# A change to a kernel

A Trainium2 kernel in raw Bass. Each change is traced through the code before it is run; then its result is given, and at the end why.

## The inputs

From the reference program:

~~~python
D_MODEL = 1024
BATCH = 1
SEQ = 512
DEPTH = 1
DEC_BATCH = 8
DEC_SEQ = 8
PAST_LEN = 256
PAGE_SIZE = 128
HEAD_DIM = 64
CONV_DIM = 512
CONV_WIDTH = 3
DIL_PAIRS = ((128, 1), (512, 4), (2048, 16))
DIL_GROUP_HEADS = 4
DIL_HEADS = DIL_GROUP_HEADS * len(DIL_PAIRS)
DIL_DIM = DIL_HEADS * HEAD_DIM
DIL_OUT_DIM = DIL_GROUP_HEADS * HEAD_DIM
DIL_BLOCK = 128
NSA_HEADS = 8
NSA_KV_HEADS = 2
NSA_GROUP = NSA_HEADS // NSA_KV_HEADS
NSA_Q_DIM = NSA_HEADS * HEAD_DIM
NSA_KV_DIM = NSA_KV_HEADS * HEAD_DIM
CMP_BLOCK = 32
CMP_STRIDE = 16
CMP_HIDDEN = 128
SEL_BLOCK = 64
SEL_TOPK = 16
SEL_FORCE = 1000.0
SEL_QCHUNK = 64
NSA_WINDOW = 512
WIN_BLOCK = 128
REL_BUCKETS = 32
REL_MAX_DIST = 2048
N_BIAS_HEADS = DIL_HEADS + NSA_HEADS
N_EXPERTS = 16
N_EXPERT_GROUPS = 4
EXPERTS_PER_GROUP = N_EXPERTS // N_EXPERT_GROUPS
TOP_K = 2
D_EXPERT = 512
MOE_BLOCK = 128
PLE_DIM = 256
DEEPNORM_ALPHA = (2 * DEPTH) ** 0.25
DEEPNORM_BETA = (8 * DEPTH) ** -0.25
LN_EPS = 1e-5
NEG = -1e30
~~~

The reference program's inputs, by name, type and shape:

~~~text
x_prompt: float32 [1, 512, 1024]
x_sample: float32 [8, 8, 1024]
state_conv: float32 [1, 8, 2, 512]
cache_dil_w128: float32 [1, 8, 128, 2, 4, 64]
cache_dil_w512: float32 [1, 8, 256, 2, 4, 64]
cache_dil_w2048: float32 [1, 8, 256, 2, 4, 64]
cache_nsa_win: float32 [1, 8, 256, 2, 2, 64]
cache_nsa_kv: float32 [1, 20, 128, 4, 2, 64]
page_table: int32 [8, 2]
p_prompt: float32 [1, 1, 512, 256]
p_sample: float32 [1, 8, 8, 256]
w_in: float32 [1, 1024, 8216]
conv_w: float32 [1, 3, 512]
cmp_pos: float32 [1, 2, 32, 64]
cmp_w1: float32 [1, 2, 2048, 128]
cmp_w2: float32 [1, 2, 128, 64]
w_branch_conv: float32 [1, 512, 1024]
w_branch_dil: float32 [1, 256, 1024]
w_branch_nsa: float32 [1, 512, 1024]
w_out: float32 [1, 1024, 1024]
ln1_g: float32 [1, 1024]
ln1_b: float32 [1, 1024]
ln2_g: float32 [1, 1024]
ln2_b: float32 [1, 1024]
router_w: float32 [1024, 16]
router_b: float32 [16]
expert_w_gate: float32 [1, 16, 1024, 512]
expert_w_up: float32 [1, 16, 1024, 512]
expert_w_down: float32 [1, 16, 512, 1024]
ple_w_gate: float32 [1, 1024, 1024]
ple_w_proj: float32 [1, 256, 1024]
rel_bias: float32 [32, 20]
~~~

## The kernel

This version passes the check below. Parts that the changes do not touch are left out, as marked.

~~~python
from contextlib import ExitStack
import numpy as np
import concourse.bass as bass
from concourse import mybir
F32 = mybir.dt.float32
I32 = mybir.dt.int32
U32 = mybir.dt.uint32
ALU = mybir.AluOpType
ACT = mybir.ActivationFunctionType
AX_X = mybir.AxisListType.X
P = 128
D = 1024
KC = D // P
# ... lines 14 to 19 left out
QT = SEQ // P
# ... lines 21 to 58 left out
    for kind, (step, reach) in enumerate([(1, 511), (1, 128), (4, 512), (16, 2048)]):
# ... lines 60 to 120 left out
    if kind in ("dil_q", "nsa_q"):
        return a % 2 == 1
    return kind in ACT_EMPTIES
def owners(tasks, by_act):
    done, out = [0, 0], []
    for kind, a in tasks:
# ... lines 127 to 141 left out
    kind, _, qt = unit
# ... lines 143 to 173 left out
N_EARLY = 4 * KC
# ... lines 175 to 210 left out
def fill_plan():
    fills = []
    for step in range(N_PAIRS + 1):
        fills += [("pair", v, f) for part in range(3) for v in turned_pairs(step) for f in pair_part(v, part)]
    for kind, a, b in SAMPLE_STEPS:
# ... lines 216 to 224 left out
PAIR_FILLS = [x for x in FILLS if x[0] == "pair"]
TILE_ORDER = [QT] + list(range(QT))
PLACE = {i: x for x, i in enumerate(TILE_ORDER)}
def later_tasks():
    t = []
    t += [("gate", (0, b)) for b in (1, 2)]
    for c in range(KC):
        if c + 1 < KC:
            t += [("gate", (c + 1, b)) for b in (1, 2)]
        t += [("branch", (c, b)) for b in (1, 2)]
    for x, i in enumerate(TILE_ORDER):
        t += [("mix", i)]
        if x:
            t += [("x1_T", (TILE_ORDER[x - 1], h)) for h in range(2)]
    first, final = TILE_ORDER[0], TILE_ORDER[-1]
    t += [("p_T", first), ("ple_gate", first), ("ple_proj", first)]
    t += [("x1_T", (final, h)) for h in range(2)] + [("router", 0)]
    t += [("p_T", i) for i in TILE_ORDER[1:]] + [("affinity", 0)]
    for i in TILE_ORDER[1:]:
# ... lines 244 to 253 stand in the diff
def weight_order():
    order = []
    for few in SETS:
        experts = list(dict.fromkeys(r for p in few for r in pass_owners(p)))
        order += [(r, j) for j in range(3) for r in experts]
    return order
WEIGHTS = weight_order()
WEIGHT_AT = {w: n for n, w in enumerate(WEIGHTS)}
NEXT_SET = {few: after for few, after in zip(SETS, SETS[1:] + ((),))}
# ... lines 263 to 269 stand in the diff
    at = {}
    for n, t in enumerate(proj):
        at[t] = n
    later = later_tasks()
    l_owner, l_act, l_dve = owners(later, later_by_act)
    lat = {t: n for n, t in enumerate(later)}
    fill_at = {f: n for n, f in enumerate(FILLS)}
    f_owner, f_act, f_dve = owners([(k, (w, f)) for k, w, f in FILLS], lambda k, a: k in ("pair", "probs") or (k == "keys" and a[1] % 2 == 1))
    ring_at = {f: n for n, f in enumerate(PAIR_FILLS)}
    def group_of(kind, a):
        if kind == "rows":
            return 4 + a[0], 0
# ... lines 282 to 284 left out
    for n, (kind, a) in enumerate(proj):
        if kind in FEATURE or kind == "rows":
            group_done[group_of(kind, a)[0]] = n + 1
    ctx = ExitStack()
    with ctx:
        arena = ctx.enter_context(nc.sbuf_tensor("arena", [P, 53200], F32))
        ps = ctx.enter_context(nc.psum_tensor("ps", [P, 8, 512], F32))
        def sem(name):
            return ctx.enter_context(nc.semaphore(name))
        def sems(name, n):
            return [sem(f"{name}{i}") for i in range(n)]
        def view(off, *shape):
            n = int(np.prod(shape))
            flat = arena[:, off:off + n]
            if len(shape) == 1:
                return flat
            names = "abcde"[:len(shape)]
            sizes = {c: s for c, s in zip(names, shape)}
            return flat.rearrange(f"p ({' '.join(names)}) -> p {' '.join(names)}", **sizes)
        def dram(name, shape, dt=F32):
            return nc.dram_tensor(name, shape, dt, kind="Internal").ap()
        xT = view(0, KC, TOK)
# ... lines 307 to 318 left out
        xtok = view(38904, NT, D)
# ... lines 320 to 351 left out
        early_gate = [view(30712 + 1536 * i, KC, P) for i in range(2)]
        early_conv = [view(31736 + 1536 * i, 4, P) for i in range(2)]
        gate_w = [view(o, KC, 2, 256) for o in (4608, 8704, 26616, 30712)]
        w_nsa = view(38904, 4, D)
        w_dil = view(43000, 2, D)
        sig = [view(50688 + 576 * i, TOK) for i in range(2)]
        gated = view(45048, TOK)
        mT = view(14976, KC, TOK)
        w_out = view(4608, KC, D)
        res = view(46720, NT, D)
        x1T = view(42112, KC, TOK)
        ln = view(38016, 4, D)
        ple_w = view(20480, KC, D)
        ple_p = view(28672, 2, D)
        p_tok = view(30720, NT, 256)
        pT = view(32000, 2, TOK)
        router_parts = view(33152, TOK)
        ple_sig = [view(33728 + 1024 * i, D) for i in range(2)]
        group_score = view(37744, NT, 4)
        group_hot = view(37764, NT, 4)
        pair_sums = view(37784, NT, 4, 6)
        ahead = view(35776, N_EXP, N_EXP)
        e_count, e_key, e_place, e_four, e_twelve, e_room, e_base, e_shift = (view(36032 + 16 * i, N_EXP) for i in range(8))
        e_seat, e_top = view(36160, N_EXP), view(36176, 1)
# ... lines 376 to 386 stand in the diff
        before = view(51968, P)
        ones = view(52096, P)
        ramp = view(52224, 52)
        unseen = view(52280, QT, PROMPT_CMP)
        conv_w = view(52404, 4, 3)
        token_f = view(52416, NT)
        rel = view(52424, 20)
        nsa_gate = view(52444, NT, 24)
        gate_s = view(52564, 4, 3)
        router_w = view(52576, KC, 16)
        router_wide = view(52576, KC * 16 + 16)
        pick = view(53100, 16)
# ... lines 399 to 418 left out
        x1_d = dram("x1_d", [TOK, D])
        list_d = dram("list_d", [P * N_BLOCK, 1], I32)
        y_d = dram("y_d", [N_BLOCK * P, D])
# ... lines 422 to 463 left out
        later_filled = sem("later_filled")
        act_later, dve_later = sem("act_later"), sem("dve_later")
# ... lines 466 to 474 left out
        xg_in = sems("xg_in", 2)
        x_turned, gated_done, up_done, h_turned, down_done = (sem(s) for s in
            ("x_turned", "gated_done", "up_done", "h_turned", "down_done"))
        act_x, dve_x, silu_done, h_ready, hT_ready = (sem(s) for s in ("act_x", "dve_x", "silu_done", "h_ready", "hT_ready"))
        half_down = sem("half_down")
        act_y, dve_y, y_stored = sem("act_y"), sem("dve_y"), sems("y_stored", 2)
        over = {name: sem("over_" + name) for name in
                ("w", "x", "x_turned", "act_x", "dve_x", "gated", "up", "silu", "h", "h_turned", "hT", "down",
# ... lines 483 to 487 left out
        def bank(n, b):
            return ps[:, 2 * (n % 4) + b, :]
        def pair(n):
            return ps[:, 2 * (n % 4):2 * (n % 4) + 2, :]
# ... lines 492 to 501 left out
        def product_parts(n, i, rows):
            if i < QT:
                return [(rows.rearrange("p (h c) -> p h c", h=2), pair(n))]
# ... lines 505 to 517 left out
        def weights_of(kind, a):
            g, col = group_of(kind, a)
            w = GROUPS[g][1]
            slot = wslot[g % WSLOTS][:, 0:KC * w].rearrange("p (k c) -> p k c", k=KC)
# ... lines 522 to 553 left out
        def pair_turned(v):
            return fill_at["pair", v, len(pair_fills(v)) - 1] + 1
        def pair_added(v):
            return ring_at["pair", v, len(pair_fills(v)) - 1] + 1
        def turn_bank(f):
            return ps[:, 4 + f % 2, :]
# ... lines 560 to 569 left out
        def later_emptied(eng, *task):
            wait_emptied(eng, l_owner, lat[task], act_later, dve_later)
# ... lines 572 to 574 left out
        def copy_rows(eng, n, a):
            c, i = a
            m, w, dst = token_rows(i), GROUPS[4 + c][1], (768, 0, 384)[c]
            for h in range(1 if i < QT else 2):
# ... lines 579 to 581 left out
                last = nc.scalar.copy(out, src) if p_owner[n][0] else nc.vector.tensor_copy(out, src)
# ... lines 583 to 591 left out
        def _(sp):
            for i in range(NT):
                sp.dma_start(xtok[0:token_rows(i), i, :], x_rows(i)).then_inc(x_in[i], 16)
                if i == 0:
                    sp.dma_start(ident, C["c_ident"]).then_inc(const_in, 16)
            def load_group(g):
# ... lines 598 to 600 left out
                dst = wslot[g % WSLOTS][:, 0:KC * w].rearrange("p (k c) -> p k c", k=KC)
# ... lines 602 to 612 left out
            for h, signal in ((0, first_in), (1, w_in[0])):
                sp.dma_start(wslot[0][:, 0:KC * w].rearrange("p (k c) -> p k c", k=KC)[:, :, w // 2 * h:w // 2 * (h + 1)],
# ... lines 615 to 711 left out
            for kind, a, b in SAMPLE_STEPS:
                if kind == "early" and a % 4 == 3 and a // 4 + 2 < KC:
# ... lines 714 to 720 left out
            def load_gates(cc):
                for b in range(2):
                    c0 = MERGE0 + D * (b + 1) + 256 * cc
# ... lines 724 to 737 left out
            sp.wait_ge(later_filled, lat["gate", (3, 2)] + 1)
            sp.dma_start(w_out, A["w_out"][0].rearrange("(k p) c -> p k c", p=P)).then_inc(w_out_in, 16)
            sp.wait_ge(later_filled, lat["branch", (KC - 1, 2)] + 1)
            later_emptied(sp, "branch", (KC - 1, 2))
            for i in TILE_ORDER:
# ... lines 743 to 755 left out
            for n, (r, j) in enumerate(WEIGHTS):
                if n == 0:
                    sp.wait_ge(later_filled, lat["mix", TILE_ORDER[-1]] + 1)
                if n == 5:
                    sp.wait_ge(later_filled, lat["ple_gate", TILE_ORDER[-1]] + 1)
                if n == 7:
                    sp.wait_ge(later_filled, len(later))
                    sp.wait_ge(act_later, l_act)
                    sp.wait_ge(dve_later, l_dve)
# ... lines 765 to 772 left out
            with sp.If(most > 0):
                sp.wait_ge(down_done, N_PASS)
                with sp.Fori(1, N_MORE + 1) as b:
                    sp.wait_ge(over["down"], b)
                    for j, name in enumerate(names):
                        src = A[name][0][bass.ds((b + N_EXP - 1) % N_EXP, 1)].rearrange("o (p k) c -> p (o k) c", p=P)
                        sp.dma_start(ring_w[j].rearrange("p (k c) -> p k c", k=src.shape[1]), src).then_inc(over["w"], 16)
# ... lines 780 to 785 left out
        def _(pe):
# ... lines 787 to 799 left out
            for n, (kind, a) in enumerate(proj):
# ... lines 801 to 807 left out
                if kind == "x_T":
# ... lines 809 to 811 left out
                    for k in range(4):
                        mm = nc.tensor.transpose(bank(n, 0)[:, k * m:(k + 1) * m],
                                                 xtok[0:m, i, (4 * h + k) * P:(4 * h + k + 1) * P], ident[0:m, 0:m])
# ... lines 815 to 820 left out
                elif kind == "state_T":
                    pe.wait_ge(early_in, 16 * 8)
                    for c in range(4):
                        mm = nc.tensor.transpose(bank(n, 0)[:, 19 * c:19 * c + 19], state_tok[0:19, c * P:(c + 1) * P],
                                                 ident[0:19, 0:19])
                elif kind == "pos_T":
                    mm = nc.tensor.transpose(bank(n, 0)[:, 0:64], pos_tok[0:64], ident[0:64, 0:64])
                elif kind in FEATURE:
# ... lines 829 to 831 left out
                    mm = feature_major(n, weights_of(kind, a), KC, xT)
                elif kind == "rows":
# ... lines 834 to 836 left out
                    slot = wslot[(4 + c) % WSLOTS][:, 0:KC * w].rearrange("p (k c) -> p k c", k=KC)
                    if i < QT:
                        for k in range(KC):
                            mm = nc.tensor.matmul(bank(n, 0)[0:m, 0:w], xT[:, k, i * P:i * P + m], slot[:, k, :],
                                                  start=(k == 0), stop=(k == KC - 1))
                    else:
                        mm = two_halves(n, i, lambda k: xT[:, k], lambda k, h: slot[:, k, w // 2 * h:w // 2 * (h + 1)], KC)
                elif kind == "u_T":
                    pe.wait_ge(u_ready, 1)
                    for c in range(4):
                        mm = nc.tensor.transpose(bank(n, 0)[0:18, c * P:(c + 1) * P], u_last[:, c, :], ident)
                elif kind == "win_k_T":
                    for i in range(NT):
                        proj_emptied(pe, "rows", (0, i))
                    for i in range(NT):
                        m = token_rows(i)
                        dst = bank(n, 0)[:, i * P:(i + 1) * P] if i < QT else bank(n, 1)[:, 0:m]
                        mm = nc.tensor.transpose(dst, vtok[0:m, i, WIN_K:WIN_K + P], ident[0:m, 0:m])
                elif kind == "page_T":
                    pe.wait_ge(page_in[a % 2], 32 * (a // 2 + 1))
                    for kv in range(2):
                        for g in range(2):
                            mm = nc.tensor.transpose(bank(n, 0)[:, (2 * kv + g) * P:(2 * kv + g + 1) * P],
                                                     pages[a % 2][:, g, kv * P:(kv + 1) * P], ident)
                elif kind == "k_rows":
                    proj_emptied(pe, *(("dil_k", a) if a < 6 else ("cmp", (2, 0, 1)[a - 6])))
                    for i in range(NT):
# ... lines 864 to 866 left out
                        mm = nc.tensor.transpose(dst, src[:, i * P:i * P + m], ident)
# ... lines 868 to 898 left out
            def pair_scores(v, first, end):
                kind, h, qt = PAIRS_P[v]
                widths = segments(PAIRS_P[v])
                for x in range(first, end):
# ... lines 903 to 914 left out
                    nc.tensor.matmul(ps[:, n % 4, 0:w], query, keys, start=True, stop=True).then_inc(pair_scored, 1)
            def pair_turn(v, f):
                n = fill_at["pair", v, f]
# ... lines 918 to 921 left out
                for x, (s, a, w) in enumerate(part):
                    pe.wait_ge(pair_scaled, pair_steps(v) + (2 if joint else 2 * s + 2))
                    for r in range(2):
                        mm = nc.tensor.transpose(turn_bank(n)[0:w, (2 * x + r) * P:(2 * x + r + 1) * P],
                                                 pair_seg(v, r, s, a, w), ident)
                mm.then_inc(turned, 1)
            def pair_sums(v, f):
                kind, h, qt = PAIRS_P[v]
                fill_emptied(pe, "pair", v, f)
                if f == 0 and v >= 2:
                    pe.wait_ge(pair_out, v - 1)
                dst = ps[:, 6 + v % 2, :]
                fills = pair_fills(v)
                part = ring[ring_at["pair", v, f] % RING]
# ... lines 936 to 959 left out
            def scores(u):
# ... lines 961 to 967 left out
                for s, w in enumerate(widths):
# ... lines 969 to 971 left out
                    dst = ps[:, seg % 2, :]
# ... lines 973 to 988 left out
            def turn(u):
                pe.wait_ge(scaled, u + 1)
                tiles = key_tiles(UNITS[u])
                for f in range((len(tiles) + 3) // 4):
# ... lines 993 to 995 left out
                    for x, (s, a, w) in enumerate(tiles[4 * f:4 * f + 4]):
                        mm = nc.tensor.transpose(turn_bank(n)[0:w, x * P:(x + 1) * P],
                                                 probs_of(u, s, a, w), ident)
                    mm.then_inc(turned, 1)
            def turn_keys(n, b):
                pe.wait_ge(k_in[n % 2], 96 * (n // 2 + 1))
                keys = k_cache[n % 2]
                for f in (2 * b, 2 * b + 1):
# ... lines 1004 to 1011 left out
                    for x, c in enumerate(cols):
                        mm = nc.tensor.transpose(turn_bank(m)[:, x * P:(x + 1) * P], keys[:, c:c + P], ident)
                    mm.then_inc(turned, 1)
            def sums(u):
# ... lines 1016 to 1020 left out
                dst = ps[:, 6 + u % 2, :]
# ... lines 1022 to 1053 left out
            def turn_sums(u):
# ... lines 1055 to 1057 left out
                for pr in range(2 if UNITS[u][0] == "sdil" else 1):
                    mm = nc.tensor.transpose(turn_bank(m)[:, pr * P:(pr + 1) * P], sum_rows[u % 2][:, pr * P:(pr + 1) * P], ident)
                mm.then_inc(turned, 1)
            def early_product(x):
                c, branch, b = x // 4, x % 4 // 2, x % 2
                dst = ps[:, 2 + b, 0:HALF]
# ... lines 1064 to 1066 left out
                else:
# ... lines 1068 to 1070 left out
                    lhs, rhs, chunks = early_gate[c % 2], xT, KC
# ... lines 1072 to 1114 left out
            pe.wait_ge(early_dve, 2 * KC)
            pe.wait_ge(out_read, len(UNITS))
            pe.wait_ge(dve_turned, f_dve)
            for n, (kind, a) in enumerate(later):
                if n >= 4:
                    wait_emptied(pe, l_owner, n - 4, act_later, dve_later)
                if kind == "gate":
# ... lines 1122 to 1124 left out
                    mm = feature_major(n, lambda k: w[:, k, b - 1, c % 2 * P:(c % 2 + 1) * P], KC, xT)
# ... lines 1126 to 1130 left out
                elif kind == "mix":
                    pe.wait_ge(w_out_in, 16)
                    if PLACE[a] == 0:
                        later_emptied(pe, "branch", (KC - 1, 2))
                    mm = two_halves(n, a, lambda k: mT[:, k], lambda k, h: w_out[:, k, 512 * h:512 * h + 512], KC)
                elif kind == "x1_T":
# ... lines 1137 to 1139 left out
                    for k in range(4):
                        mm = nc.tensor.transpose(bank(n, 0)[:, k * m:(k + 1) * m],
                                                 res[0:m, i, (4 * h + k) * P:(4 * h + k + 1) * P], ident[0:m, 0:m])
                elif kind == "router":
                    pe.wait_ge(late_in, 96)
                    for i in range(NT):
                        for h in range(2):
                            later_emptied(pe, "x1_T", (i, h))
                    for h in range(2):
                        for k in range(KC):
# ... lines 1150 to 1152 left out
                elif kind == "affinity":
                    later_emptied(pe, "router", 0)
# ... lines 1155 to 1157 left out
                                              start=True, stop=True)
                elif kind == "p_T":
                    pe.wait_ge(ple_in, 80)
                    m = token_rows(a)
                    for k in range(2):
                        mm = nc.tensor.transpose(bank(n, 0)[:, k * m:(k + 1) * m], p_tok[0:m, a, k * P:(k + 1) * P],
                                                 ident[0:m, 0:m])
                elif kind in ("ple_gate", "ple_proj"):
                    gate = kind == "ple_gate"
                    if gate:
                        for h in range(2):
                            later_emptied(pe, "x1_T", (a, h))
                    else:
# ... lines 1171 to 1176 stand in the diff
                        for x in range(i + 1):
                            mm = nc.tensor.matmul(bank(n, 0)[:, 16 * i:16 * i + 16], before if x == i else ones,
                                                  routing(5)[:, x, :], start=(x == 0), stop=(x == i))
# ... lines 1180 to 1191 stand in the diff
                if len(set(owners_p)) == 1:
                    return [(owners_p[0], slice(0, P))]
                if owners_p[0] == owners_p[1] and owners_p[2] == owners_p[3]:
                    return [(owners_p[2 * x], slice(64 * x, 64 * x + 64)) for x in range(2)]
                return [(r, slice(32 * x, 32 * x + 32)) for x, r in enumerate(owners_p)]
            def weights_ready(p, j):
                for r in dict.fromkeys(pass_owners(p)):
                    n = WEIGHT_AT[r, j]
                    pe.wait_ge(ew_in[n % WRING], 16 * (n // WRING + 1))
            def matrix(r, j):
                return ring_w[WEIGHT_AT[r, j] % WRING].rearrange("p (k c) -> p k c", k=4 if j == 2 else KC)
            def up_product(p, j):
                for k in range(KC):
                    for r, rows in shares(p):
                        mm = nc.tensor.matmul(ps[rows, up_bank(p, j), :], xgT[p % 3][:, k, rows], matrix(r, j)[:, k, :],
                                              start=(k == 0), stop=(k == KC - 1))
                return mm
            def down_product(p):
                for h in range(2):
# ... lines 1211 to 1241 stand in the diff
                if x >= 0:
                    q, was = UP_ORDER[x]
# ... lines 1244 to 1251 stand in the diff
                weights_ready(p, 1)
                bank_read(p, 1)
                up_product(p, 1).then_inc(up_done, 1)
            def down(p):
                pe.wait_ge(hT_ready, p + 1)
                weights_ready(p, 2)
                down_product(p)
            def turn_hidden(p):
                pe.wait_ge(h_ready, p + 1)
# ... lines 1261 to 1272 stand in the diff
                    if p > few[0]:
                        turn_hidden(p - 1)
                for x, p in enumerate(few):
                    if x < len(after):
                        next_rows(after[x])
                    down(p)
                    if x == 0:
                        turn_hidden(few[-1])
                for p in after[len(few):]:
                    next_rows(p)
            most = pe.value_load(count_i[0:1, :], min_val=0, max_val=TOK)
            with pe.If(most > 0):
                pe.wait_ge(act_y, N_PASS)
                pe.wait_ge(dve_y, N_PASS)
                pe.nop().then_inc(over["down"], 1)
                with pe.Fori(1, N_MORE + 1) as b:
                    pe.wait_ge(over["x"], 16 * b)
                    turn_x(xg[0]).then_inc(over["x_turned"], 1)
                    pe.wait_ge(over["act_x"], b)
                    pe.wait_ge(over["dve_x"], b)
                    pe.wait_ge(over["w"], 48 * b)
                    more_up(0).then_inc(over["gated"], 1)
                    more_up(1).then_inc(over["up"], 1)
                    pe.wait_ge(over["h"], b)
                    turn_h(silu[0]).then_inc(over["h_turned"], 1)
                    pe.wait_ge(over["hT"], b)
                    more_down().then_inc(over["down"], 1)
                pe.wait_ge(over["act_y"], N_MORE)
                pe.wait_ge(over["dve_y"], N_MORE)
            pe.wait_ge(act_y, N_PASS)
            pe.wait_ge(dve_y, N_PASS)
            pe.wait_ge(dve_later, l_dve)
            def residual(i):
                m = token_rows(i)
                for h in range(2):
                    nc.tensor.matmul(bank(i, h)[0:m, :], ident[0:m, 0:m], res[0:m, i, 512 * h:512 * h + 512],
# ... lines 1309 to 1324 left out
        def _(act):
            link = chained(act, act_chain)
            for n, (kind, a) in enumerate(proj):
# ... lines 1328 to 1331 left out
                if kind == "x_T":
# ... lines 1333 to 1335 left out
                    last = nc.scalar.copy(xT[:, 4 * h:4 * h + 4, i * P:i * P + m], src)
                elif kind == "conv_c":
                    last = nc.scalar.copy(halves(conv_tmp[:, a]), pair(n)[:, :, 0:HALF])
                elif kind == "u_T":
                    last = nc.scalar.copy(u_rows[0:18], bank(n, 0)[0:18, :])
                elif kind == "cmp":
# ... lines 1342 to 1344 left out
                    link(nc.scalar.copy(halves(cmp_rows[:, a]), pair(n)[:, :, 0:HALF]))
                    for dst, src in pair_pieces(a, 0, cmp_rows[:, a, 0:SEQ]):
                        last = nc.scalar.copy(dst, src)
# ... lines 1348 to 1351 left out
                elif kind in ("dil_q", "nsa_q"):
                    c = a + (6 if kind == "nsa_q" else 0)
                    last = nc.scalar.mul(halves(qT[:, c]), pair(n)[:, :, 0:HALF], -SCALE)
                elif kind == "dil_k":
                    last = nc.scalar.copy(halves(kT[:, a]), pair(n)[:, :, 0:HALF])
                elif kind == "hidden":
# ... lines 1358 to 1366 left out
                    for g in range(2):
                        c0 = (NCMP + 1) * g
                        b = gelu_b[:, 2 * a + g:2 * a + g + 1]
                        link(nc.scalar.copy(b, bank(n, 0)[:, c0 + NCMP:c0 + NCMP + 1]))
# ... lines 1371 to 1386 left out
            def take_pair(v, f):
                part = pair_fills(v)[f]
                n, x = fill_at["pair", v, f], ring_at["pair", v, f]
# ... lines 1390 to 1393 left out
                nc.scalar.copy(ring[x % RING][0:w, 0:wide, :],
# ... lines 1395 to 1399 left out
            def take_keys(n, f):
# ... lines 1401 to 1403 left out
                nc.scalar.copy(dst, turn_bank(m)[:, 0:2 * dst.shape[2]].rearrange("p (r c) -> p r c", r=2)).then_inc(act_turned, 1)
# ... lines 1405 to 1417 left out
            def take_turned(u):
                tiles = key_tiles(UNITS[u])
                for f in range((len(tiles) + 3) // 4):
# ... lines 1421 to 1426 left out
                    while x < len(part):
# ... lines 1428 to 1431 left out
                        last = nc.scalar.copy(probsT[u % 2][0:w, 4 * f + x:4 * f + y, :],
# ... lines 1433 to 1460 left out
            def early_gate_taken(x):
                c, b = x // 4, x % 2
                act.wait_ge(early_filled, x + 1)
                nc.scalar.activation(mT[:, c, b * HALF:(b + 1) * HALF], ps[:, 2 + b, 0:HALF], ACT.Sigmoid).then_inc(early_act, 1)
# ... lines 1465 to 1477 left out
            def root(i):
                act.wait_ge(var_ready, i + 1)
                m = token_rows(TILE_ORDER[i] if i < NT else i - NT)
                nc.scalar.activation(lnsd[0:m, 1:2], lnsd[0:m, 0:1], ACT.Sqrt).then_inc(sqrt_ready, 1)
            for n, (kind, a) in enumerate(later):
# ... lines 1483 to 1487 left out
                act.wait_ge(later_filled, n + 1)
                if kind == "gate":
                    c, b = a
                    x = 2 * c + b - 1
                    if x >= 2:
                        act.wait_ge(dve_later, l_owner[lat["branch", (c - 1, b)]][1])
                    last = nc.scalar.activation(halves(sig[x % 2]), pair(n)[:, :, 0:HALF], ACT.Sigmoid)
                elif kind == "x1_T":
                    i, h = a
                    m = token_rows(i)
                    src = bank(n, 0)[:, 0:4 * m].rearrange("p (k t) -> p k t", k=4)
                    last = nc.scalar.copy(x1T[:, 4 * h:4 * h + 4, i * P:i * P + m], src)
# ... lines 1500 to 1505 stand in the diff
                    act.wait_ge(route_zeroed, 1)
                    src = bank(n, 0)[:, 0:16 * NT].rearrange("p (i e) -> p i e", e=16)
                    nc.scalar.activation(routing(0)[:, 0:QT, :], src[:, 0:QT, :], ACT.Sigmoid)
                    last = nc.scalar.activation(routing(0)[0:NS, QT, :], src[0:NS, QT, :], ACT.Sigmoid)
                elif kind == "ple_gate":
                    x = PLACE[a]
                    if x >= 2:
                        act.wait_ge(dve_later, l_owner[lat["ple_proj", TILE_ORDER[x - 2]]][1])
                    for out, product in product_parts(n, a, ple_sig[x % 2]):
# ... lines 1515 to 1529 stand in the diff
                    act.wait_ge(gated_done, p + 1)
                    if p >= 3:
                        act.wait_ge(h_turned, p - 2)
                    nc.scalar.activation(silu[p % 3], ps[:, up_bank(p, 0), :], ACT.Silu).then_inc(silu_done, 1)
                    if p == 0:
                        next_rows(1)
                for x, p in enumerate(few):
                    if x < len(after):
                        next_rows(after[x])
                    act.wait_ge(half_down, p + 1)
                    if p >= 2:
                        act.wait_ge(y_stored[p % 2], 16 * (p // 2))
                    take_y(p % 2).then_inc(act_y, 1)
                for p in after[len(few):]:
                    next_rows(p)
            most = act.value_load(count_i[0:1, :], min_val=0, max_val=TOK)
            with act.If(most > 0):
                with act.Fori(1, N_MORE + 1) as b:
# ... lines 1548 to 1554 stand in the diff
                root(NT + i)
                act.wait_ge(rstd_ready, i + 1)
                m = token_rows(i)
                nc.scalar.activation(res[0:m, i, :].rearrange("p (h c) -> p h c", h=2), pair(i)[0:m], ACT.Identity,
                                     bias=lnsd[0:m, 3:4], scale=lnsd[0:m, 2:3])\
                  .then_inc(normalized, 1)
        @block.vector
        def _(dve):
            link = chained(dve, dve_chain)
            v = nc.vector
            for c in range(4):
                ins = v.memset(uext_flat[:, c, 0:2], 0.0)
            ins.then_inc(zeroed, 1)
            dve.wait_ge(zeroed, 1)
            link(v.memset(ones, 1.0))
            for n, (kind, a) in enumerate(proj):
# ... lines 1571 to 1578 left out
                elif kind == "bias_row":
                    for t in range(4):
                        last = v.tensor_scalar(bias_rows[32 * t:32 * t + 20, :].rearrange("p (h c) -> p h c", h=2),
                                               pair(n)[32 * t:32 * t + 20, :, 0:320], -1.0, None, ALU.mult)
# ... lines 1583 to 1587 left out
                elif kind == "conv_h":
# ... lines 1589 to 1599 left out
                    if a == 3:
                        dve.engine_nop().then_inc(u_ready, 1)
# ... lines 1602 to 1616 left out
                elif kind == "conv_b":
                    if a == 0:
                        dve.wait_ge(dve_emptied, p_owner[at["conv_h", 3]][1])
                    last = v.tensor_tensor(halves(yconvT[:, a]), pair(n)[:, :, 0:HALF], halves(conv_tmp[:, a]), ALU.mult)
# ... lines 1621 to 1624 left out
                elif kind == "cmp":
                    last = v.tensor_copy(halves(kT[:, 6]), pair(n)[:, :, 0:HALF])
# ... lines 1627 to 1636 left out
                elif kind in ("dil_q", "nsa_q"):
                    c = a + (6 if kind == "nsa_q" else 0)
                    last = v.tensor_scalar(halves(qT[:, c]), pair(n)[:, :, 0:HALF], -SCALE, None, ALU.mult)
# ... lines 1640 to 1646 left out
                elif kind == "cmp_v":
                    if a == 0:
                        last = v.tensor_copy(vcp[0:PROMPT_CMP], bank(n, 0)[0:PROMPT_CMP, 0:P])
                    else:
                        last = v.tensor_copy(vcs[0:SAMPLE_CMP].rearrange("p (h s) c -> p h (s c)", h=2), pair(n)[0:SAMPLE_CMP])
# ... lines 1652 to 1658 left out
            def pair_biased(v, s):
# ... lines 1660 to 1663 left out
                for r in range(2):
# ... lines 1665 to 1667 left out
                    nc.vector.tensor_tensor_reduce(v_out, ps[:, n % 4, 0:w], pair_table(v, r, s, w), 1.0, CLAMP,
# ... lines 1669 to 1684 left out
            def scale_segment(v, s):
                _, h, qt = PAIRS_P[v]
                scale = pair_stat[v % 2][2]
                for r in range(2):
                    gate = nsa_gate[:, qt, 8 * s + 4 * r + h:8 * s + 4 * r + h + 1]
                    seg = pair_seg(v, r, s, 0, segments(PAIRS_P[v])[s])
                    nc.vector.tensor_scalar(seg, seg, scale[:, r, s:s + 1], gate, ALU.mult, ALU.mult).then_inc(pair_scaled, 1)
            def take_pair_sums(v):
# ... lines 1693 to 1695 left out
                nc.vector.tensor_copy(dst[:, h, qt * P:(qt + 1) * P], ps[:, 6 + v % 2, 0:P]).then_inc(pair_out, 1)
# ... lines 1697 to 1701 left out
            def early_gated(x):
# ... lines 1703 to 1705 left out
                v.tensor_tensor(part, part, ps[:, 2 + b, 0:HALF], ALU.mult).then_inc(early_dve, 1)
# ... lines 1707 to 1712 left out
            def biased_scores(u):
# ... lines 1714 to 1717 left out
                for s, w in enumerate(segments(UNITS[u])):
                    dve.wait_ge(scored, 3 * u + s + 1)
                    ins = v.tensor_tensor_reduce(probs_of(u, s, 0, w), ps[:, (3 * u + s) % 2, 0:w],
# ... lines 1721 to 1740 left out
            def take_sums(u):
                kind, h, qt = UNITS[u]
                dve.wait_ge(summed, u + 1)
                src = ps[:, 6 + u % 2, :]
# ... lines 1745 to 1833 left out
            def choose_experts():
                aff, score, masked, first, second, both, tmp = (routing(k) for k in range(7))
                later_emptied(dve, "affinity", 0)
# ... lines 1837 to 1867 left out
            def place_tokens(n):
# ... lines 1869 to 1913 left out
                dve.engine_nop().then_inc(indices_ready, 1)
                return v.memset(e_top, 0.0)
            branches = 0
            for n, (kind, a) in enumerate(later):
# ... lines 1918 to 1921 left out
                dve.wait_ge(later_filled, n + 1)
                if kind == "branch":
                    c, b = a
                    later_emptied(dve, "gate", a)
                    src, g = pair(n)[:, :, 0:HALF], halves(sig[branches % 2])
# ... lines 1927 to 1929 left out
                elif kind == "mix":
                    m = token_rows(a)
                    x = res[:, a, :]
                    if PLACE[a] == 0:
                        link(v.memset(routing(0), 1.0))
                        dve.engine_nop().then_inc(route_zeroed, 1)
# ... lines 1936 to 1938 left out
                    ins.then_inc(dve_later, 1)
                    wait_emptied(dve, l_owner, n, act_later, dve_later)
# ... lines 1941 to 1944 left out
                elif kind == "x1_T":
# ... lines 1946 to 1949 left out
                elif kind == "ple_proj":
                    m = token_rows(a)
                    later_emptied(dve, "ple_gate", a)
                    for g, product in product_parts(n, a, ple_sig[PLACE[a] % 2]):
                        ins = v.tensor_tensor(g, g, product, ALU.mult)
                    link(ins)
                    dve.wait_ge(x1_stored[a], 16)
                    for h in range(2):
                        dve.wait_ge(later_filled, lat["x1_T", (a, h)] + 1)
                    last = v.scalar_tensor_tensor(out=res[0:m, a, :], in0=res[0:m, a, :], scalar=ALPHA,
                                                  in1=ple_sig[PLACE[a] % 2][0:m], op0=ALU.mult, op1=ALU.add)
                elif kind == "rank":
# ... lines 1962 to 1972 stand in the diff
                    dve.wait_ge(up_done, p - 2)
                take_x(p % 3).then_inc(dve_x, 1)
            def hidden_rows(p):
                dve.wait_ge(up_done, p + 1)
                dve.wait_ge(silu_done, p + 1)
                v.tensor_tensor(silu[p % 3], silu[p % 3], ps[:, up_bank(p, 1), :], ALU.mult).then_inc(h_ready, 1)
            def turned_hidden(p):
                dve.wait_ge(h_turned, p + 1)
# ... lines 1981 to 1987 stand in the diff
                    next_rows(1)
                if not after:
                    for j in range(2):
                        for i in range(NT):
                            last = v.tensor_scalar(gate_diag[:, j, i, :], ident, gates2[:, j, i:i + 1], None, ALU.mult)
                    last.then_inc(diag_ready, 1)
                for p in few:
                    hidden_rows(p)
                    if p > few[0]:
                        turned_hidden(p - 1)
                for x, p in enumerate(few):
                    if x < len(after):
                        next_rows(after[x])
                    dve.wait_ge(down_done, p + 1)
                    if p >= 2:
                        dve.wait_ge(y_stored[p % 2], 16 * (p // 2))
                    take_y(p % 2).then_inc(dve_y, 1)
                    if x == 0:
                        turned_hidden(few[-1])
                for p in after[len(few):]:
                    next_rows(p)
            most = dve.value_load(count_i[0:1, :], min_val=0, max_val=TOK)
            with dve.If(most > 0):
                with dve.Fori(1, N_MORE + 1) as b:
                    dve.wait_ge(over["x_turned"], b)
# ... lines 2013 to 2019 stand in the diff
                    take_y(0).then_inc(over["dve_y"], 1)
            def gain(i):
                x = res[0:token_rows(i), i, :]
                dve.wait_ge(normalized, i + 1)
                link(v.tensor_tensor(x, x, ln[0:token_rows(i), 2, :], ALU.mult))
                v.tensor_tensor(x, x, ln[0:token_rows(i), 3, :], ALU.add).then_inc(combined, 1)
            for i in range(NT):
                m = token_rows(i)
                dve.wait_ge(weighed, i + 1)
                row_statistics(i, [bank(i, h) for h in range(2)])
                if i:
                    gain(i - 1)
# ... lines 2032 to 2037 left out
        def _(pool):
# ... lines 2039 to 2111 left out
            for i in TILE_ORDER:
# ... lines 2113 to 2117 left out
            for j in range(2):
                for i in range(NT):
                    m = token_rows(i)
                    pool.indirect_dma_start(list_d, bass.IndirectOffsetOnAxis(ap=dst_i[0:m, j, i:i + 1], axis=0),
                                            token[0:m, i:i + 1], None).then_inc(listed, 16)
            pool.wait_ge(listed, 160)
            by_block = list_d.bitcast(U32).rearrange("(b p) o -> p (b o)", p=P)
            pool.dma_start(block_tok[:, 0:N_PASS], by_block[:, 0:N_PASS], allow_slow_non_contiguous=True).then_inc(list_in, 16)
            pool.wait_ge(list_in, 16)
            for i in range(NT):
                pool.wait_ge(x1_stored[i], 16)
            def gather(p):
                pool.indirect_dma_start(xg[p % 2], None, x1_d, bass.IndirectOffsetOnAxis(ap=block_tok[:, p:p + 1], axis=0))\
                    .then_inc(xg_in[p % 2], 16)
            gather(0)
            gather(1)
            for p in (2, 3):
                pool.wait_ge(x_turned, p - 1)
                gather(p)
            def gather_behind(q):
                if q + 2 < N_PASS:
                    pool.wait_ge(x_turned, q + 1)
                    gather(q + 2)
            for few in SETS:
                after = NEXT_SET[few]
                for x, p in enumerate(few):
                    if x < len(after):
                        gather_behind(after[x])
                    pool.wait_ge(act_y, p + 1)
                    pool.wait_ge(dve_y, p + 1)
                    pool.dma_start(y_d[p * P:(p + 1) * P, :], y_exp[p % 2]).then_inc(y_stored[p % 2], 16)
                for p in after[len(few):]:
                    gather_behind(p)
            def all_stored():
                pool.wait_ge(y_stored[0], 16 * N_PASS // 2)
# ... lines 2153 to 2161 left out
            with pool.If(most > 0):
# ... lines 2163 to 2165 left out
                with pool.Fori(1, N_MORE + 1) as b:
                    pool.wait_ge(over["down"], b)
                    last = nc.gpsimd.tensor_copy(zeros_i[:, 0:1].bitcast(U32), block_tok[:, bass.ds(b + N_PASS - 1, 1)])
                    last.then_inc(over["list"], 1)
                    pool.wait_ge(over["list"], b)
                    spare = zeros_i[:, 1:2].bitcast(F32)
                    nc.gpsimd.tensor_tensor(spare, spare, spare, ALU.add)
                    pool.indirect_dma_start(xg[0], None, x1_d, bass.IndirectOffsetOnAxis(ap=zeros_i[:, 0:1].bitcast(U32), axis=0))\
                        .then_inc(over["x"], 16)
                    pool.wait_ge(over["act_y"], b)
                    pool.wait_ge(over["dve_y"], b)
                    pool.dma_start(y_d[bass.ds((b + N_PASS - 1) * P, P), :], y_exp[0]).then_inc(over["stored"], 16)
                    pool.wait_ge(over["stored"], 16 * b)
# ... lines 2179 to 2185 left out
OUTPUTS = [
    ("y_prompt", (1, SEQ, D)), ("y_sample", (NSEQ, TNEW, D)),
# ... lines 2188 to 2212 left out
~~~

## The check

Each version is built for the chip and then run in the instruction-level simulator with its race detector on. The run must end, and the outputs must be finite and agree with the reference within bounds. A version can fail by a data race, a semaphore race, a deadlock, NaN or inf, wrong values, a read of memory that it has not written, or a refusal by the build. The simulator fills memory that was never written with NaN and refuses most reads of bytes that still belong to an earlier tile. The race detector takes semaphore waits and drains, with what follows from them, as order. Queue order serves between TensorE's matmuls and transposes, except in the row-tile case below; on another engine it does not order a compute instruction's write after an earlier compute instruction's read, whatever the distance. It also counts as data races, when nothing orders them, two engines on one PSUM bank and 32-partition quadrant, reads included; two matmuls from different row tiles of one tiling mode into one bank and quadrant; and two Pool instructions in which different Q7 cores both read or both write the same 16 partitions, the cores being counted from each operand's start partition. A wait on an engine's compute instruction covers its earlier compute instructions. Most reads of SBUF or PSUM bytes last written under another tensor's name are refused, padding included.

## Change 1, to the kernel above

~~~diff
--- before.py
+++ after.py
@@ -244,10 +244,12 @@
         t += [("ple_gate", i)]
         if i == TILE_ORDER[1]:
             t += [("rank", 0)]
+        if i == TILE_ORDER[-1]:
+            t += [("xg_T", 0)]
         t += [("ple_proj", i)]
     return t
 def later_by_act(kind, a):
-    return kind in ("gate", "ple_gate", "router", "affinity", "p_T") or (kind == "x1_T" and a[1] == 1)
+    return kind in ("gate", "ple_gate", "router", "affinity", "p_T", "xg_T") or (kind == "x1_T" and a[1] == 1)
 def pass_owners(p):
     return OWNER[4 * p:4 * p + 4]
 SETS = ((0, 1), (2, 3, 4), (5, 6, 7), (8, 9), (10, 11))
@@ -263,7 +265,8 @@
 LAST_PASS = {r: p for p in range(N_PASS) for r in pass_owners(p)}
 UP_ORDER = [(p, j) for few in SETS for j in range(2) for p in few]
 def up_bank(p, j):
-    return 2 + UP_ORDER.index((p, j)) % 2
+    return 4 + UP_ORDER.index((p, j)) % 2
+Y_BANKS = (7, 0)
 def kernel_body(nc, A, C, O):
     proj = projection_tasks()
     p_owner, p_act, p_dve = owners(proj, emptied_by_act)
@@ -376,11 +379,11 @@
         def routing(k):
             return view(36864 + 80 * k, NT, 16)
         ring_w = [view(4096 * i, 4096) for i in range(WRING)]
-        xgT = [view(32768 + 1024 * i, KC, P) for i in range(3)]
+        xgT = [view(42112 + 1024 * i, KC, P) for i in range(3)]
         silu = [view(35840 + D_EXP * i, D_EXP) for i in range(3)]
         xg = [view(38016 + 1024 * i, D) for i in range(2)]
-        hT = [view(42112 + 512 * i, 4, P) for i in range(2)]
-        y_exp = [view(43136 + 1024 * i, D) for i in range(2)]
+        hT = [view(32768 + 512 * i, 4, P) for i in range(2)]
+        y_exp = [view(33792 + 1024 * i, D) for i in range(2)]
         picked = [[view(12288 + 2048 * i + 1024 * j, D) for j in range(2)] for i in range(NT)]
         gate_diag = view(45184, 2, NT, P)
         ident = view(51840, P)
@@ -1171,6 +1174,11 @@
                         later_emptied(pe, "p_T", a)
                     lhs, w, chunks = (x1T, ple_w, KC) if gate else (pT, ple_p, 2)
                     mm = two_halves(n, a, lambda k: lhs[:, k], lambda k, h: w[:, k, 512 * h:512 * h + 512], chunks)
+                elif kind == "xg_T":
+                    pe.wait_ge(xg_in[0], 16)
+                    columns = xg[0].rearrange("t (p k) -> t k p", k=KC)
+                    for k in range(KC):
+                        mm = nc.tensor.transpose(bank(n, k // 4)[:, k % 4 * P:(k % 4 + 1) * P], columns[:, k], ident)
                 elif kind == "rank":
                     pe.wait_ge(chosen, 1)
                     for i in range(NT):
@@ -1180,12 +1188,10 @@
                     for i in range(NT):
                         mm = nc.tensor.matmul(bank(n, 1)[:, 0:16], ones, routing(5)[:, i, :], start=(i == 0), stop=(i == NT - 1))
                 mm.then_inc(later_filled, 1)
-            pe.wait_ge(act_later, l_act)
-            pe.wait_ge(dve_later, l_dve)
             def turn_x(rows):
                 columns = rows.rearrange("t (p k) -> t k p", k=KC)
                 for k in range(KC):
-                    mm = nc.tensor.transpose(ps[:, k // 4, k % 4 * P:(k % 4 + 1) * P], columns[:, k], ident)
+                    mm = nc.tensor.transpose(ps[:, 2 + k // 4, k % 4 * P:(k % 4 + 1) * P], columns[:, k], ident)
                 return mm
             def shares(p):
                 owners_p = pass_owners(p)
@@ -1211,31 +1217,30 @@
                     pe.wait_ge((act_y, dve_y)[h], p)
                     for k in range(4):
                         for r, rows in shares(p):
-                            mm = nc.tensor.matmul(ps[rows, 5 + h, :], hT[p % 2][:, k, rows],
+                            mm = nc.tensor.matmul(ps[rows, Y_BANKS[h], :], hT[p % 2][:, k, rows],
                                                   matrix(r, 2)[:, k, 512 * h:512 * h + 512], start=(k == 0), stop=(k == 3))
                     mm.then_inc((half_down, down_done)[h], 1)
             def more_up(j):
                 w = ring_w[j].rearrange("p (k c) -> p k c", k=KC)
                 for k in range(KC):
-                    mm = nc.tensor.matmul(ps[:, 2 + j, :], xgT[0][:, k, :], w[:, k, :], start=(k == 0), stop=(k == KC - 1))
+                    mm = nc.tensor.matmul(ps[:, 4 + j, :], xgT[0][:, k, :], w[:, k, :], start=(k == 0), stop=(k == KC - 1))
                 return mm
             def more_down():
                 w = ring_w[2].rearrange("p (k c) -> p k c", k=4)
                 for h in range(2):
                     for k in range(4):
-                        mm = nc.tensor.matmul(ps[:, 5 + h, :], hT[0][:, k, :], w[:, k, 512 * h:512 * h + 512],
+                        mm = nc.tensor.matmul(ps[:, Y_BANKS[h], :], hT[0][:, k, :], w[:, k, 512 * h:512 * h + 512],
                                               start=(k == 0), stop=(k == 3))
                 return mm
             def turn_h(rows):
                 columns = rows.rearrange("t (p k) -> t k p", k=4)
                 for k in range(4):
-                    mm = nc.tensor.transpose(ps[:, 4, k * P:(k + 1) * P], columns[:, k], ident)
+                    mm = nc.tensor.transpose(ps[:, 6, k * P:(k + 1) * P], columns[:, k], ident)
                 return mm
             def next_rows(p):
                 pe.wait_ge(xg_in[p % 2], 16 * (p // 2 + 1))
-                if p:
-                    pe.wait_ge(act_x, p)
-                    pe.wait_ge(dve_x, p)
+                pe.wait_ge(act_x, p)
+                pe.wait_ge(dve_x, p)
                 turn_x(xg[p % 2]).then_inc(x_turned, 1)
             def bank_read(p, j):
                 x = UP_ORDER.index((p, j)) - 2
@@ -1244,8 +1249,12 @@
                     pe.wait_ge((silu_done, h_ready)[was], q + 1)
             def gated(p):
                 weights_ready(p, 0)
-                pe.wait_ge(act_x, p + 1)
-                pe.wait_ge(dve_x, p + 1)
+                if p:
+                    pe.wait_ge(act_x, p + 1)
+                    pe.wait_ge(dve_x, p + 1)
+                else:
+                    later_emptied(pe, "xg_T", 0)
+                    later_emptied(pe, "ple_proj", TILE_ORDER[-2])
                 bank_read(p, 0)
                 up_product(p, 0).then_inc(gated_done, 1)
             def up(p):
@@ -1261,12 +1270,14 @@
                 if p:
                     pe.wait_ge(hT_ready, p)
                 turn_h(silu[p % 3]).then_inc(h_turned, 1)
-            next_rows(0)
+            pe.nop().then_inc(x_turned, 1)
             for few in SETS:
                 after = NEXT_SET[few]
                 for p in few:
                     gated(p)
                     if p == 0:
+                        pe.wait_ge(act_later, l_act)
+                        pe.wait_ge(dve_later, l_dve)
                         next_rows(1)
                 for p in few:
                     up(p)
@@ -1500,6 +1511,8 @@
                 elif kind == "p_T":
                     m = token_rows(a)
                     last = nc.scalar.copy(pT[:, :, a * P:a * P + m], bank(n, 0)[:, 0:2 * m].rearrange("p (k t) -> p k t", k=2))
+                elif kind == "xg_T":
+                    last = nc.scalar.copy(xgT[0].rearrange("p k t -> p (k t)"), pair(n).rearrange("p h c -> p (h c)"))
                 elif kind == "router":
                     last = nc.scalar.copy(halves(router_parts), pair(n)[:, :, 0:HALF])
                 elif kind == "affinity":
@@ -1515,15 +1528,15 @@
                         last = nc.scalar.activation(out, product, ACT.Sigmoid)
                 last.then_inc(act_later, 1)
             def take_x(s):
-                return nc.scalar.copy(xgT[s][:, 0:4, :], ps[:, 0, :].rearrange("p (k t) -> p k t", k=4))
+                return nc.scalar.copy(xgT[s][:, 0:4, :], ps[:, 2, :].rearrange("p (k t) -> p k t", k=4))
             def take_y(s):
-                return nc.scalar.copy(y_exp[s][:, 0:512], ps[:, 5, :])
+                return nc.scalar.copy(y_exp[s][:, 0:512], ps[:, Y_BANKS[0], :])
             def next_rows(p):
                 act.wait_ge(x_turned, p + 1)
                 if p >= 3:
                     act.wait_ge(up_done, p - 2)
                 take_x(p % 3).then_inc(act_x, 1)
-            next_rows(0)
+            act.nop().then_inc(act_x, 1)
             for few in SETS:
                 after = NEXT_SET[few]
                 for p in few:
@@ -1548,7 +1561,7 @@
                     act.wait_ge(over["x_turned"], b)
                     take_x(0).then_inc(over["act_x"], 1)
                     act.wait_ge(over["gated"], b)
-                    nc.scalar.activation(silu[0], ps[:, 2, :], ACT.Silu).then_inc(over["silu"], 1)
+                    nc.scalar.activation(silu[0], ps[:, 4, :], ACT.Silu).then_inc(over["silu"], 1)
                     act.wait_ge(over["down"], b + 1)
                     take_y(0).then_inc(over["act_y"], 1)
             for i in range(NT):
@@ -1962,11 +1975,11 @@
                     last = place_tokens(n)
                 last.then_inc(dve_later, 1)
             def take_x(s):
-                return v.tensor_copy(xgT[s][:, 4:8, :], ps[:, 1, :].rearrange("p (k t) -> p k t", k=4))
+                return v.tensor_copy(xgT[s][:, 4:8, :], ps[:, 3, :].rearrange("p (k t) -> p k t", k=4))
             def take_hT(s):
-                return v.tensor_copy(hT[s], ps[:, 4, :].rearrange("p (k t) -> p k t", k=4))
+                return v.tensor_copy(hT[s], ps[:, 6, :].rearrange("p (k t) -> p k t", k=4))
             def take_y(s):
-                return v.tensor_copy(y_exp[s][:, 512:1024], ps[:, 6, :])
+                return v.tensor_copy(y_exp[s][:, 512:1024], ps[:, Y_BANKS[1], :])
             def next_rows(p):
                 dve.wait_ge(x_turned, p + 1)
                 if p >= 3:
@@ -1981,7 +1994,7 @@
                 if p >= 2:
                     dve.wait_ge(down_done, p - 1)
                 take_hT(p % 2).then_inc(hT_ready, 1)
-            next_rows(0)
+            dve.engine_nop().then_inc(dve_x, 1)
             for few in SETS:
                 after = NEXT_SET[few]
                 if few == SETS[0]:
@@ -2013,7 +2026,7 @@
                     take_x(0).then_inc(over["dve_x"], 1)
                     dve.wait_ge(over["up"], b)
                     dve.wait_ge(over["silu"], b)
-                    v.tensor_tensor(silu[0], silu[0], ps[:, 3, :], ALU.mult).then_inc(over["h"], 1)
+                    v.tensor_tensor(silu[0], silu[0], ps[:, 5, :], ALU.mult).then_inc(over["h"], 1)
                     dve.wait_ge(over["h_turned"], b)
                     take_hT(0).then_inc(over["hT"], 1)
                     dve.wait_ge(over["down"], b + 1)
~~~

### Trace

1. Hunks in order.
- `later_tasks`: new task `("xg_T", 0)` before the last `ple_proj`; `later_by_act` gives it to ScalarE.
- `up_bank` 2/3 → 4/5; `Y_BANKS = (7, 0)`.
- Arena: `xgT` → 42112+1024i, `hT` → 32768+512i, `y_exp` → 33792+1024i.
- PE `xg_T`: waits `xg_in[0]` ≥ 16, eight transposes into `bank(n, 0..1)`.
- PE waits on `act_later`/`dve_later` leave the end of the loop; `turn_x` → banks 2, 3.
- `down_product`/`more_down` → banks 7, 0; `more_up` → 4, 5; `turn_h` → 6; `next_rows` loses `if p`.
- `gated(0)` waits for `xg_T` and `ple_proj` of `TILE_ORDER[-2]`.
- PE `next_rows(0)` → `pe.nop().then_inc(x_turned, 1)`; the removed waits return after `gated(0)`.
- ACT: copy `pair(n)` → `xgT[0]`; bank renames; `next_rows(0)` → nop on `act_x`.
- DVE: bank renames; `next_rows(0)` → `engine_nop` on `dve_x`.

2. Task indices. D = 1024, KC = 8, QT = 4, NT = 5, `TILE_ORDER` = [4,0,1,2,3]. Gates and branches fill n = 0..31. Five `mix` and eight `x1_T` fill 32..44. Then `p_T` 4 = 45, `ple_gate` 4 = 46, `ple_proj` 4 = 47, `x1_T` (3,0),(3,1) = 48, 49, `router` 50, `p_T` 0..3 = 51..54, `affinity` 55. Tail: `ple_gate` 0 = 56, `rank` 57, `ple_proj` 0 = 58, tile 1 = 59, 60, tile 2 = 61, 62, `ple_gate` 3 = 63, `xg_T` = 64, `ple_proj` 3 = 65. Banks by `2 * (n % 4)`: 62 → 4,5; 63 → 6,7; 64 → 0,1; 65 → 2,3.

3. Is the new copy legal and its source free? `pair(64)` is banks 0–1, 1024 contiguous fp32 per partition, into 1024 words; ScalarE already reads two banks per instruction, and both regroupings are contiguous. Before task 64 PE runs `wait_emptied(..., n - 4, ...)`, so task 60 has left banks 0,1. ACT waits `later_filled` ≥ 65 before copying. Closed.

4. Does `xgT[0]` (42112..43136) overwrite live `x1T` (42112 onward, KC × TOK)? The last PE readers of `x1T` are `router` (50) and `ple_gate` 3 (63), both before 64, and `later_filled` ≥ 65 rides on the last transpose of task 64, which covers earlier PE instructions. Task 65 reads `pT` (32000), not `x1T`. Writers: the `x1_T` copies, waited by PE in `router`. All views share the tensor `arena`, so no name changes. The same wait orders `xgT[1..2]` later.

5. Can `pe.wait_ge(xg_in[0], 16)` at task 64 deadlock? `gather(0)` needs `listed`, `list_in`, `x1_stored`; the list follows `place_tokens` at task 57, and `x1` stores follow the `mix` tasks. The Pool loop before it (lines 2113–2117) is left out. `xg[0]` = 38016..39040 overlaps `ln` rows 0 (38016..39040); the printed Pool order is unchanged, and the `mix` work using it precedes `x1_stored`. SP waits `later_filled` ≥ 66 at weight 7, which PE does not need inside the loop. No cycle in printed lines.

6. `gated(0)` without the full waits. It writes `up_bank(0,0)` = bank 4, last used by task 62; `later_emptied(pe, "ple_proj", 2)` closes that. It reads `xgT[0]`, closed by `later_emptied(pe, "xg_T", 0)`. Next come `act_later` ≥ `l_act`, `dve_later` ≥ `l_dve`, then `turn_x` into banks 2,3 (task 65, now emptied). `gated(1)` takes bank 5; banks 6, 7, 0 are used later still. PSUM is clean.

7. `silu[0]` = 35840..36352. ACT writes it after `gated_done` ≥ 1. Formerly that implied `dve_later` ≥ `l_dve`; now it implies DVE through task 62 and ACT through 64. The range holds `ahead` (35776..36032) and the `e_*` views (36032..36177), used by `place_tokens` at task 57, covered by the task-62 wait. Task 65 uses `ple_sig[PLACE[3] % 2]` = `ple_sig[0]` = 33728..34752 and `res`, disjoint. Weights for pass 0: `WEIGHTS` 0.. in ring slots, SP waits unchanged.

8. `hT` 32768..33792 and `y_exp` 33792..35840 overlap `pT`, `router_parts`, `ple_sig`. `take_hT` follows `h_turned`, `take_y` follows `half_down`/`down_done`, all behind the restored PE waits. `ring_w` with slots of 4096 ends at 32768 for eight slots, as before. `gate_diag` starts at 45184 = end of `xgT[2]`. No clash.

9. The nop on `x_turned`. Old increment 1 sat on `turn_x(xg[0])`. Users: Pool `for p in (2, 3): pool.wait_ge(x_turned, p - 1); gather(p)`. With p = 2 the wait is ≥ 1 and `gather(2)` writes `xg[0]`, which task 64's transposes read. Does value 1 now mean those reads finished? The Trainium skill, PSUM — Partial Sum Buffer, states that a nop is a sequencer instruction that waits only for earlier instructions to be dispatched, so its increment is not a completion signal. What waits precede the nop on PE? Task 65 does `wait_emptied` of task 61 and `later_emptied(pe, "p_T", 3)` (task 54). Task 61 emptied implies `later_filled` ≥ 62 only. The waits `act_later` ≥ `l_act` that would cover task 64 were removed from this spot; `later_emptied(pe, "xg_T", 0)` comes in `gated(0)`, after the nop. Pool's own earlier waits (`listed`, `list_in`, `x1_stored`) concern tasks up to 57. So no semaphore chain puts the completion of task 64's reads of `xg[0]` before the DMA write of `gather(2)`. The check's rule "A wait on an engine's compute instruction covers its earlier compute instructions" would close it only if a nop counted as an engine instruction; the skill page classes it apart. The passing code's `pe.nop()` on `over["down"]` stands after explicit `act_y`/`dve_y` waits, which carry the order there. Finding: a write-after-read on `xg[0]` with nothing ordering it.

10. The nop on `act_x`. PE `next_rows(1)` waits `act_x` ≥ 1 and `dve_x` ≥ 1, but `act_later`/`dve_later` at full count precede it, so the real order for banks 2,3 holds. Counts: each semaphore gets 1 from its nop, then p+1 after pass p, matching `gated(p)`. Increment 2 of `act_x` follows `x_turned` ≥ 2, which follows PE's wait on `act_x` ≥ 1, so the increments are ordered. For `x_turned`, increment 2 comes after many PE waits issued behind the nop.

11. Expert loop banks. Up products alternate 4,5 with `bank_read`; `down_product` waits `act_y`/`dve_y` ≥ p for banks 7, 0; ACT reads 7, DVE reads 0; ACT 2, DVE 3; DVE 6. A consistent renaming, also in the overflow loop. `residual` follows `act_y`, `dve_y` ≥ N_PASS, and banks 2–6 are emptied before the last down product.

12. Weighing. Banks, arena moves and counts close. The open item is step 9: `gather(2)` overwrites `xg[0]` on the strength of a trailing nop. It is on every schedule, since the missing edge is structural. The doubt is whether the detector lets a nop's increment cover earlier PE work; if so, the version would pass. The forecast is a data race on `xg[0]`.

Verdict before the run: it fails with a data race (chance of passing: 30 in 100).

### Result

The version failed with a data race.

~~~text
RaceCondition: Single-core race (core 0)
WRITE(arena) without proper synchronization with prior op READ(arena) which is PE instruction #2743, but this WRITE is only synchronized with PE instructions through #2722. The current op is SDMA packets on SWDGE queue 0 (qPoolDynamic) engines 0,1,2,3,4,5,6,7,8,9,10,11,12,13,14,15 (#94 on engine 0).
Prior Instruction I-5482 :  PE Matmult wait:S[xg_in0]>=16 out=[dt.float32@ps_set:[[4096, 128], [1, 128]]] in=[dt.float32@arena_set+51840:[[53200, 128], [1, 128]], dt.float32@arena_set+38016:[[53200, 128], [8, 128]]] start_tensor_calc=True stop_tensor_calc=True is_transpose=True tile_size=(128, 128) tile_position=(0, 0) 
Current Instruction I-9452 :  PL DMACopy out=[dt.float32@arena_set+38016:[[53200, 128], [1, 1024]]] in=[dt.float32@x1_d_set:[[1024, 576], [1, 1024]], dt.uint32@arena_set+52922:[[53200, 128], [1, 1]], R[Pool_last_index_9450]] queue=qPoolDynamic mode=Copy oob_is_err=True cce_op=AluOpType.bypass single_packet=False ant_dge_precooked=False  update:S[xg_in0]+=16
~~~

## Trying a fix

Step 9 found it: PE #2743 is task 64's first transpose, reading `xg[0]` at arena 38016; `gather(2)` overwrites it, ordered only after PE #2722. The nop needs that task's completion. `later_emptied(pe, "xg_T", 0)` before it supplies this; the other nops' reads have their own waits.

~~~diff
--- before.py
+++ after.py
@@ -1271,4 +1271,5 @@
                     pe.wait_ge(hT_ready, p)
                 turn_h(silu[p % 3]).then_inc(h_turned, 1)
+            later_emptied(pe, "xg_T", 0)
             pe.nop().then_inc(x_turned, 1)
             for few in SETS:
~~~

ScalarE copies task 64 only after `later_filled` reaches 65, so the new wait puts all eight transposes before the nop and hence before `gather(2)`. No count changes, and ScalarE needs nothing from `x_turned` for that copy, so no cycle arises. The risks are a later race in the moved views or banks that this one hid, and the ordering of the nop's increment against the second one on `x_turned`. Both look closed. Chance of passing: 85 in 100.

The patched version passed the check.

The run confirms that waiting for ScalarE's emptying of task 64 before the nop closes the race, and no other fault showed; the patched version was not run on a chip. The patch cures the fault. It also holds `gather(2)` until the `xgT[0]` copy is done, which reading `xg[0]` does not require; `gated(0)` repeats that wait anyway. A Pool wait on `later_filled` for task 64 before `gather(2)` would be another place.

## Why change 1 failed

The deciding rule comes from the Trainium skill, PSUM — Partial Sum Buffer: an increment on a trailing nop fires once earlier instructions are dispatched, not completed. In the passing kernel the first `x_turned` increment rode on the last transpose of `turn_x(xg[0])`, so it meant that the rows had been read. By the skill page a chip is exposed too: pass 2's rows can replace pass 0's before they are transposed, depending on timing (not run).

The trace in hindsight. Step 9 decided it, by the real cause. The message settles the doubt of step 12: the detector does not let a nop cover earlier PE work that no wait or drain before it covers. Step 5 rested on the unprinted Pool loop, step 7 on the unprinted body of `place_tokens` and on `D_EXP`, step 8 on an assumed eight ring slots. The patched version keeps those places and the nops on `act_x` and `dve_x`, so they trip nothing in the simulator; on a chip, not run. The trace named no second fault, and the run of the patched version showed none.

To carry over. When a change replaces a producing instruction's increment with a nop to keep a semaphore count, list every waiter of that value on every engine, buffer-refilling DMAs included, and check that the moved instruction's completion still orders what follows that wait: through a wait or an explicit drain before the nop, or through another wait that the waiter's engine makes before the dependent work, as PE's restored waits on `act_later` and `dve_later` do for the nops on `act_x` and `dve_x`.
